# A change to a kernel

A Trainium2 kernel in Tile. Each change is traced through the code before it is run; then its result is given, and at the end why.

## The inputs

From the reference program:

~~~python
D_MODEL = 1024
BATCH = 1
SEQ = 256
DEPTH = 2
CTX_LEN = 256
GRID_W = 64
HEAD_DIM = 64
ATTN_WIDTH = D_MODEL // 2
SGU_WIDTH = D_MODEL // 4
FOURIER_WIDTH = D_MODEL // 4
MIX_WIDTH = ATTN_WIDTH + SGU_WIDTH + FOURIER_WIDTH
N_Q_HEADS = ATTN_WIDTH // HEAD_DIM
N_KV_HEADS = N_Q_HEADS // 4
KV_WIDTH = N_KV_HEADS * HEAD_DIM
SGU_HEAD_DIM = 64
N_SGU_HEADS = SGU_WIDTH // SGU_HEAD_DIM
FOURIER_GROUP_DIM = 64
N_FOURIER_GROUPS = FOURIER_WIDTH // FOURIER_GROUP_DIM
IN_WIDTH = ATTN_WIDTH + 2 * KV_WIDTH + 2 * SGU_WIDTH + FOURIER_WIDTH
Q_END = ATTN_WIDTH
K_END = Q_END + KV_WIDTH
V_END = K_END + KV_WIDTH
U_END = V_END + SGU_WIDTH
G_END = U_END + SGU_WIDTH
WINDOW = 128
BLOCK = 128
CHUNK = 128
D_FF = 4 * D_MODEL
ROPE_THETA = 10000.0
EPS = 1e-6
NEG_INF = -1e30
DEPTH_2 = 1
PLE_DIM = 256
LRU_WIDTH = D_MODEL
LRU_BLOCKS = 8
LRU_BLOCK = LRU_WIDTH // LRU_BLOCKS
CONV_WIDTH = 4
LRU_C = 8.0
LRU_A_MIN = 0.9
LRU_A_MAX = 0.999
GLA_HEADS = 4
GLA_RANK = 16
GLA_TAU = 16.0
def setup_inputs(seed=0):
    out = dict(first_inputs(seed))
    for name, value in second_inputs(seed + 1).items():
        if name != "x":
            out[name + "_2"] = value
    return out
def setup_inputs(seed=0):
    import zlib
    import numpy as np
    out = dict(_drawn_inputs(seed))
    spreads = {}
    factors = {'sink': 8.0,
     'b_sgu': 7.235,
     'g_sgu': 36.945,
     'ln2_g_2': 8.696,
     'ln2_b_2': 8.138,
     'w_ple_gate_2': 23.648,
     'b_ple_gate_2': 200.0,
     'p_2': 5.972,
     'w_ple_2': 5.931}
    for name, (base, spread) in spreads.items():
        noise = np.random.default_rng([zlib.crc32(name.encode()), seed]).standard_normal(out[name].shape)
        drawn = base * np.exp(spread * noise) if base else spread * noise
        out[name] = __import__('jax').numpy.asarray(drawn.astype(out[name].dtype))
    for name, factor in factors.items():
        out[name] = (out[name] * factor).astype(out[name].dtype)
    return out
~~~

## The kernel

This version passes the check below. Parts that the changes do not touch are left out, as marked.

~~~python
import math
from contextlib import ExitStack
import numpy as np
import concourse.bass as bass
import concourse.tile as tile
from concourse import mybir
from concourse._compat import with_exitstack
F32 = mybir.dt.float32
F32R = mybir.dt.float32r
U8 = mybir.dt.uint8
U32 = mybir.dt.uint32
I32 = mybir.dt.int32
AF = mybir.ActivationFunctionType
ALU = mybir.AluOpType
AX = mybir.AxisListType
PSUM = bass.MemoryType.PSUM
P = 128
D = 1024
S = 256
T = 512
KC = 8
NE = 32
CAP = 64
EPS = 1e-6
EPS5 = 1e-5
ALPHA = 2.0 ** 0.25
XS = (256, 512, 1)
CS = (0, 256, 0)
ORDER = ("kv small q a2 t2 a3 t2 a0 t2 a1 t2 t1 u t1 g t2 f dft sx fx sc fc m1x m2x m0x m1c m2c m0c ox oc",
         "small q kv a2 t2 a3 t2 t1 u t1 g t2 f dft sx fx m1x m2x m0x ox")
BIG = 16
LEVELS = (64, 32, 16, 8, 4, 2, 1)
PRM = {}
# ... lines 34 to 41 left out
NPRM = _off
def constants():
# ... lines 44 to 66 left out
    col = np.tile(np.arange(64), 4).astype(f)
# ... lines 68 to 91 left out
    out["iota"] = np.concatenate([np.tile(np.arange(S), (P, 1)), np.arange(P)[:, None]], 1).astype(f)
    return out
def cols(v):
    v = np.asarray(v)
    return v.reshape(-1, P).T
def kmajor(w, n):
    k, m = w.shape
    return np.ascontiguousarray(w.reshape(k // P, P, m // n, n).transpose(2, 1, 0, 3))
def layout(i):
    A = {}
# ... lines 102 to 106 left out
    def put(name, blocks):
        o, n = PRM[name]
        prm[:, o:o + n] = np.concatenate(blocks, 1)
# ... lines 110 to 134 left out
    A["b_sgu"] = i["b_sgu"]
    w2 = i["w_in_2"][0]
    sp = np.cumsum([0, 1024, 1024, 512, 512, 1024, 1024, 16, 1024, 1024])
    seg = [w2[:, sp[n]:sp[n + 1]] for n in range(9)]
    A["w_in2"] = np.concatenate([kmajor(seg[n], 256) for n in (2, 3, 0, 4, 1, 7, 8, 5)])
    A["w_glr"] = np.ascontiguousarray(seg[6].reshape(KC, P, 16).transpose(1, 0, 2))
# ... lines 141 to 156 left out
def bcast(ap, parts):
    return bass.AP(tensor=ap.tensor, offset=ap.offset, ap=[[0, parts]] + list(ap.ap))
class Emit:
    def __init__(self, tc, A, out, cap=CAP):
        self.tc, self.nc, self.A, self.out, self.cap = tc, tc.nc, A, out, cap
        self.flip = 0
    def run(self):
        with ExitStack() as top:
            tc = self.tc
            self.turn = 0
            self.w1 = self.ring(top, "w1", 4, "right")
            self.rings = [self.w1] * 4
            self.cst = top.enter_context(tc.tile_pool(name="cst", bufs=1, side="left"))
            with ExitStack() as sx:
                self.xp = sx.enter_context(tc.tile_pool(name="xp", bufs=1, side="left"))
                self.load_consts()
                with ExitStack() as s1:
                    self.tm = s1.enter_context(tc.tile_pool(name="tm1", bufs=2, side="left"))
                    self.c1 = s1.enter_context(tc.tile_pool(name="c1", bufs=1, side="left"))
                    self.yp = s1.enter_context(tc.tile_pool(name="yp", bufs=3, side="left"))
                    self.wh = s1.enter_context(tc.tile_pool(name="wh1", bufs=3, side="left"))
                    self.ps = s1.enter_context(tc.tile_pool(name="ps1", bufs=2, space=PSUM))
                    self.hp = s1.enter_context(tc.tile_pool(name="hp", bufs=2, side="left"))
                    self.block1()
                self.keep = top.enter_context(tc.tile_pool(name="keep", bufs=1, side="right"))
                self.h1 = self.keep.tile([P, 2, D], F32, name="h1")
                self.io = self.const("iota", [P, S + 1], pool=self.keep)
                self.bu = self.const("b_up", [P, 512], pool=self.keep)
                self.oh0 = self.keep.tile([P, 2, 64], F32, name="oh0")
                s2, s5 = ExitStack(), ExitStack()
                self.late = s2.enter_context(tc.tile_pool(name="late", bufs=1, side="right"))
                self.tm = s2.enter_context(tc.tile_pool(name="tm2", bufs=2, side="right"))
                self.pg = top.enter_context(tc.tile_pool(name="pg", bufs=2, space=PSUM))
                self.ps = s2.enter_context(tc.tile_pool(name="ps2", bufs=3, space=PSUM))
                self.wh = s5.enter_context(tc.tile_pool(name="wh2", bufs=3, side="right"))
                with ExitStack() as s3:
                    self.b2 = s3.enter_context(tc.tile_pool(name="b2", bufs=1, side="left"))
                    self.block2()
            self.w2 = self.ring(top, "w2", 9, "left")
            yp = s5.enter_context(tc.tile_pool(name="y2", bufs=1, side="right"))
            self.y2 = [yp.tile([P, KC, S], F32R, name="y" + e) for e in ("hi", "lo")]
# ... lines 198 to 200 left out
            s5.close()
            self.w3 = self.ring(top, "w3", 5, "left")
            self.tick(5)
            self.block2_end()
# ... lines 205 to 209 left out
    def ring(self, st, name, n, side):
        pool = st.enter_context(self.tc.tile_pool(name=name, bufs=n, side=side))
        return pool
    def const(self, name, shape, dt=F32, pool=None, q=None):
        t = (pool or self.cst).tile(shape, dt, name="c_" + name)
        (q or self.nc.scalar).dma_start(t, self.A[name])
        return t
    def load_consts(self):
        nc, A, cst = self.nc, self.A, self.cst
        self.xT = self.xp.tile([P, KC, T], F32, tag="x", name="xT")
# ... lines 220 to 222 left out
        self.ones = cst.tile([P, P], F32, name="ones")
        nc.vector.memset(self.ones, 1.0)
        self.nhalf = cst.tile([P, 1], F32, name="nhalf")
        nc.vector.memset(self.nhalf, -0.5)
        self.rk = cst.tile([P, 2, NE], F32, name="rk")
        self.G = cst.tile([P, 2, NE], F32, name="G")
        self.GT = cst.tile([NE, S], F32, name="GT")
        self.sp = cst.tile([P, 8], F32, name="sp")
        self.cnt = cst.tile([1, 1], I32, name="cnt")
        self.cum = cst.tile([P, NE], F32, name="cum")
        self.ex = cst.tile([P, NE], F32, name="ex")
        self.num = cst.tile([P, NE], F32, name="num")
        self.perm = cst.tile([P, NE], F32, name="perm")
        self.pi = cst.tile([1, NE], I32, name="pi")
    def block1(self):
        nc, A = self.nc, self.A
        def load(st):
            nc.sync.dma_start(self.xT[:, :, st[0]:st[1]], A["xt"][:, :, st[0]:st[1]])
        def normed(st):
            self.xsum(st)
            R = self.spread(self.rs(self.xs[st[2]], 1.0 / D, EPS))
            x = self.ytile("xn")
            for k in range(KC):
                nc.vector.tensor_mul(x[:, k, :], self.xT[:, k, st[0]:st[1]], R[:, :S])
            return x
# ... lines 248 to 264 left out
    def pr(self, name, n=None, l=0):
        o, w = PRM[name]
        n = n or w
        return self.prm[:, o + l * n:o + l * n + n]
    def mm(self, out, lhsT, rhs, start=True, stop=True):
        self.nc.tensor.matmul(out, lhsT, rhs, start=start, stop=stop)
    def tr(self, out, in_):
        k = in_.shape[0]
        self.nc.tensor.transpose(out, in_, self.ident[:k, :k])
    def add(self, out, a, b):
        self.flip ^= 1
        (self.nc.vector if self.flip else self.nc.gpsimd).tensor_add(out, a, b)
    def bank(self, tag="mm", bufs=None, shape=(P, 512)):
        return self.ps.tile(list(shape), F32, tag=tag, name=tag, bufs=bufs)
    def aux(self):
        return self.bank("aux", 3)
    def gbank(self):
        return self.pg.tile([P, 512], F32, tag="g", name="g")
    def slot(self, pool=None):
        if pool is None:
            pool = self.rings[self.turn % len(self.rings)]
            self.turn += 1
        return pool.tile([P, 2048], F32, tag="raw", name="raw")
    def load(self, src, pool=None):
        raw = self.slot(pool)
        dst = raw
        if len(src.shape) == 3:
            dst = raw.rearrange("p (a b) -> p a b", a=src.shape[1])
        self.nc.sync.dma_start(dst, src)
        return raw
    def weight(self, src, cut):
        raw = self.load(src).rearrange("p (k n) -> p k n", n=src.shape[2])
        k, n = src.shape[1:]
        out = []
        for j in range(2):
            r = raw[:, j * k // 2:(j + 1) * k // 2, :] if cut == 0 else raw[:, :, j * n // 2:(j + 1) * n // 2]
            shape = [P] + list(r.shape[1:])
            hi = self.wh.tile(shape, F32R, tag="whi", name="whi")
            lo = self.wh.tile(shape, F32R, tag="wlo", name="wlo")
# ... lines 304 to 307 left out
    def split(self, f, hi, lo):
        self.nc.scalar.activation(hi, f, AF.Copy)
        self.nc.gpsimd.tensor_sub(lo, f, hi.bitcast(F32))
    def gemm_t(self, out, w, m, h, c0, c1, ks=range(KC), first=True, last=True):
        (wh, wl), (hh, hl) = w, h
        ks = list(ks)
        for i, k in enumerate(ks):
            a, b = wh[:, i, m * P:m * P + P], wl[:, i, m * P:m * P + P]
            self.mm(out, a, hh[:, k, c0:c1], first and i == 0, False)
            self.mm(out, a, hl[:, k, c0:c1], False, False)
            self.mm(out, b, hh[:, k, c0:c1], False, last and i == len(ks) - 1)
    def gemm_2(self, outs, w, h, c0, c1):
        for k in range(KC):
            for p, (wh, wl) in zip(outs, w):
                self.mm(p, wh[:, k, :], h[0][:, k, c0:c1], k == 0, False)
                self.mm(p, wh[:, k, :], h[1][:, k, c0:c1], False, False)
                self.mm(p, wl[:, k, :], h[0][:, k, c0:c1], False, k == KC - 1)
    def gemm_r(self, out, w, h, t0):
        hh, hl = h
        nk = w[0][0].shape[1]
        for j in range(2):
            wh, wl = w[j]
            for i in range(nk):
                k = j * nk + i
                a, b = hh[:, k, t0:t0 + P], hl[:, k, t0:t0 + P]
                self.mm(out, a, wh[:, i, :], k == 0, False)
                self.mm(out, a, wl[:, i, :], False, False)
                self.mm(out, b, wh[:, i, :], False, k == 2 * nk - 1)
    def htiles(self, n=T):
        hi = self.hp.tile([P, KC, n], F32R, tag="H", name="hhi")
        lo = self.hp.tile([P, KC, n], F32R, tag="H", name="hlo")
        return hi, lo
    def ytile(self, name):
        return self.yp.tile([P, KC, S], F32, tag="Y", name=name)
    def cols(self, sums, n=S):
        nt = n // P
        pa = self.aux()
        for q, parts in enumerate(sums):
            for t in range(nt):
                for j, s in enumerate(parts):
                    self.mm(pa[:, q * nt + t:q * nt + t + 1], s[:, t * P:t * P + P], self.ones[:, 0:1], j == 0,
                            j == len(parts) - 1)
        return pa[:, 0:nt * len(sums)]
    def rs(self, src, scale, eps):
        r = self.tm.tile([P, 4], F32, tag="r", name="r", bufs=6)[:, :src.shape[1]]
        self.nc.vector.tensor_scalar(r, src, scale, eps, op0=ALU.mult, op1=ALU.add)
        self.nc.gpsimd.tensor_tensor(r, r, self.nhalf.to_broadcast(list(r.shape)), op=ALU.pow)
        return r
    def rstd(self, parts, n, scale, eps):
        return self.spread(self.rs(self.cols([parts], n), scale, eps))
    def spread(self, r, pb=None):
        if pb is None:
            pb = self.aux()
        for t in range(r.shape[1]):
            self.tr(pb[:, t * P:t * P + P], r[:, t:t + 1].to_broadcast([P, P]))
        return pb
    def square(self, acc, src, n=2):
        nc = self.nc
        k = len(acc)
        if k < n:
            s = self.tm.tile([P, S], F32, tag="acc", name="sacc", bufs=4)
# ... lines 369 to 371 left out
        q = self.tm.tile([P, S], F32, tag="sq", name="sq", bufs=3)
# ... lines 373 to 376 left out
    def xsum(self, st):
        acc = []
        for k in range(KC):
            self.square(acc, self.xT[:, k, st[0]:st[1]])
        self.nc.vector.tensor_copy(self.xs[st[2]], self.cols([acc[:2]]))
    def pre(self, l, n, st, h, R, ks=range(KC)):
# ... lines 383 to 386 left out
        for k in ks:
            t = self.tm.tile([P, S], F32, tag="nf", name="nf")
# ... lines 389 to 393 left out
            if k % 2:
                f = self.tm.tile([P, S], F32, tag="nt", name="f")
# ... lines 396 to 399 left out
    def affine(self, l, n, st, h, x):
        nc = self.nc
        c0, c1, r = st
        g, sh = self.der[l][:, n], self.mod[l][:, 24 * n:24 * n + 8]
        for k in range(KC):
            a, b, hi = g[:, k, r:r + 1], sh[:, k, r:r + 1], h[0][:, k, c0:c1]
            f = self.tm.tile([P, S], F32, tag="nf", name="f")
            nc.scalar.activation(hi, x[:, k, :], AF.Identity, scale=a, bias=b)
            nc.vector.tensor_scalar(f, x[:, k, :], a, b, op0=ALU.mult, op1=ALU.add)
            (nc.gpsimd if k % 2 else nc.vector).tensor_sub(h[1][:, k, c0:c1], f, hi.bitcast(F32))
    def feed(self, sums, l, n, st, k, y, src, more=True):
# ... lines 411 to 414 left out
        if first:
            sums += [self.tm.tile([P, S], F32, tag="acc", name="sum%d" % i, bufs=4) for i in range(3 if more else 1)]
        q = [s if first else self.tm.tile([P, S], F32, tag="sq", name="sq", bufs=3) for s in sums]
# ... lines 418 to 425 left out
    def chain(self, st, y, sums, h=None, nxt=None):
        nc = self.nc
        c0, c1, r = st
        c = self.tm.tile([P, 3, 2], F32, tag="c", name="c")[:, :len(sums)]
# ... lines 430 to 432 left out
        if nxt:
            v = self.tm.tile([P, 2], F32, tag="r", name="v", bufs=6)
# ... lines 435 to 440 left out
        for k in range(KC):
            t = self.tm.tile([P, S], F32, tag="nt", name="nt")
# ... lines 443 to 447 left out
    def ada_setup(self):
        nc, cst = self.nc, self.c1
        sg = cst.tile([P, KC, 2], F32, name="sg")
        nc.scalar.activation(sg, self.cc, AF.Sigmoid)
        self.sil = cst.tile([P, KC, 32], F32, name="sil")
        nc.vector.memset(self.sil, 0.0)
        nc.vector.tensor_mul(self.sil[:, :, 0:2], self.cc, sg)
        self.mod = [cst.tile([P, 48, 2], F32, name="mod%d" % l) for l in range(2)]
        self.xs = [cst.tile([P, 2], F32, name="xs%d" % r) for r in range(2)]
        self.der = [cst.tile([P, 4, KC, 2], F32, name="der%d" % l) for l in range(2)]
    def ada(self, l, *gs):
        nc = self.nc
        for g in gs:
# ... lines 461 to 468 left out
            ev = self.tm.tile([P, T], F32, tag="ev", name="adev", bufs=1)
# ... lines 470 to 481 left out
    def tick(self, n=1):
        for _ in range(n):
            next(self.todo, None)
    def ada_fin(self, l, n):
        nc = self.nc
        name, sec = (("g_pre_mix", 1), ("g_pre_ff", 4), ("g_post_mix", 2), ("g_post_ff", 5))[n]
        gb = self.pr(name, 8, l)[:, :, None].to_broadcast([P, KC, 2])
        nc.vector.scalar_tensor_tensor(self.der[l][:, n], self.mod[l][:, 8 * sec:8 * sec + 8, :],
                                       1.0 if n < 2 else 0.0, gb, op0=ALU.add, op1=ALU.mult)
    def layer(self, l, streams, wkv=None):
        tc, nc, A, h = self.tc, self.nc, self.A, self.h
        with tc.tile_pool(name="mx%d" % l, bufs=1, side="left") as mx:
            m = {}
            for st in streams:
                m[st[2]] = self.ytile("mT")
            self.mixers(l, mx, h, m, wkv, ORDER[l])
        self.ff(l, streams)
    def mixers(self, l, mx, h, m, wkv, order):
# ... lines 500 to 502 left out
        qT = mx.tile([P, 4, T], F32, name="qT")
        kT = mx.tile([P, T], F32, name="kT")
        vt = mx.tile([P, 4, P], F32, name="vt")
        uT = mx.tile([P, 2, T], F32, name="uT")
        gt = mx.tile([P, 4, 256], F32, name="gt")
        ft = mx.tile([P, 4, 256], F32, name="ft")
        sk = mx.tile([P, 8], F32, name="sk")
        am = mx.tile([P, 896], F32, name="am")
        def small():
            nc.sync.dma_start(sk, bcast(A["sink"][l], P))
            nc.sync.dma_start(am, A["amask"])
        tick = self.tick
        def rope(dst):
            pr = self.aux()
            self.mm(pr[:, :256], self.rotT, dst)
            t1 = self.tm.tile([P, S], F32, tag="nt", name="rt")
            t2 = self.tm.tile([P, S], F32, tag="nf", name="rt2")
            nc.gpsimd.tensor_mul(t1, dst, self.rope[:, 0, :])
            nc.vector.tensor_mul(t2, pr[:, :256], self.rope[:, 1, :])
            nc.gpsimd.tensor_add(dst, t1, t2)
        def kv():
            w = wkv or self.weight(A["w_in"][l, 0], 1)
            vT = self.tm.tile([P, T], F32, tag="ev", name="vT", bufs=1)
# ... lines 526 to 550 left out
        def u():
            w = self.weight(A["w_in"][l, 3], 1)
            for j in range(2):
                p = self.bank()[:, :T - c0]
                self.gemm_t(p, w[j], 0, h, c0, T)
                nc.scalar.activation(uT[:, j, c0:T], p, AF.Gelu_apprx_tanh)
        def g():
            w = self.weight(A["w_in"][l, 4], 0)
            for t in range(c0 // P, 4):
                p = self.bank()[:, :256]
                self.gemm_r(p, w, h, t * P)
                nc.scalar.activation(gt[:, t, :], p, AF.Gelu_apprx_tanh)
        def f():
            w = self.weight(A["w_in"][l, 5], 0)
            for t in range(c0 // P, 4):
                p = self.bank()[:, :256]
                self.gemm_r(p, w, h, t * P)
                nc.vector.tensor_copy(ft[:, t, :], p)
        def dft():
            s = self.slot()
            nc.sync.dma_start(s[:, 0:1280], A["dft"])
            nc.sync.dma_start(s[:, 1280:1792].rearrange("p (h q) -> p h q", h=4), A["w_sgu"][l])
            for hd in range(4):
                q = hd % 2
                nc.sync.dma_start(s[64 * q:64 * q + 64, 1792 + P * (hd // 2):1920 + P * (hd // 2)],
                                  bcast(A["b_sgu"][l, hd], 64))
            self.dft = s
        def fourier(st):
            s = self.dft
            self.fourier(st, ft, s[:, 0:1024].rearrange("p (t n) -> p t n", t=2),
                         s[:, 1024:1280].rearrange("p (t n) -> p t n", t=2), m[st[2]])
        def sgu(st):
            s = self.dft
            self.sgu(mx, st, gt, uT, s[:, 1280:1792].rearrange("p (h q) -> p h q", h=4),
                     s[:, 1792:2048].rearrange("p (h q) -> p h q", h=2), self.pr("g_sgu", 2, l), m[st[2]])
        def out(st):
            y, sums = self.ytile("yT"), []
            for c in range(4):
                w = self.weight(A["w_out"][l, c], 1)
                for j in range(2):
                    p = self.bank()[:, :S]
                    self.gemm_t(p, w[j], 0, h, st[0], st[1])
                    self.feed(sums, l, 2, st, 2 * c + j, y, p)
            self.chain(st, y, sums, h, (l, 1))
# ... lines 595 to 607 left out
    def attend(self, mx, t, qT, kT, vt, sk, am, m):
# ... lines 609 to 613 left out
        for g in range(4):
# ... lines 615 to 617 left out
            s = mx.tile([P, 2, 512], F32, tag="s", name="s", bufs=2)
            z = mx.tile([P, 16], F32, tag="z", name="z", bufs=2)
# ... lines 620 to 639 left out
            if g % 2 == 0:
                pT = mx.tile([P, 8, 2, P], F32, tag="pT", name="pT", bufs=2)
# ... lines 642 to 660 left out
    def sgu(self, mx, st, gt, uT, ws, bs, gs, mT):
# ... lines 662 to 664 left out
        z = mx.tile([P, 8], F32, name="gst", tag="gst", bufs=2)
        for t in range(2):
            sq = self.tm.tile([P, 256], F32, tag="nf", name="gsq")
# ... lines 668 to 673 left out
        for hp in range(2):
# ... lines 675 to 679 left out
            tmp = self.tm.tile([P, S], F32, tag="nt", name="st")
# ... lines 681 to 684 left out
    def fourier(self, st, ft, dft_s, dft_c, mT):
        nc = self.nc
        for c in range(2):
            p = self.bank()
            for t in range(2):
                self.mm(p, ft[:, st[0] // P + t, c * P:c * P + P], dft_s[:, t, :], t == 0, t == 1)
            a = self.tm.tile([P, T], F32, tag="ev", name="fa", bufs=1)
            nc.scalar.activation(a, p, AF.Copy)
            p2 = self.bank()[:, :S]
            self.mm(p2, dft_c[:, 0, :], a[:, 0:256], True, False)
            self.mm(p2, dft_c[:, 1, :], a[:, 256:512], False, True)
            nc.vector.tensor_copy(mT[:, 6 + c, :], p2)
    def merge(self, l, mT, st, h, a, b):
        nc = self.nc
        gm = self.pr("g_mix", 8, l)
        c0, c1, _ = st
        acc = []
        for k in range(a, b):
            self.square(acc, mT[:, k, :])
        R = self.rstd(acc[:2], S, 1.0 / ((b - a) * P), EPS)
        for k in range(a, b):
            f = self.tm.tile([P, S], F32, tag="nf", name="nf")
            nc.vector.scalar_tensor_tensor(f, mT[:, k, :], gm[:, k:k + 1], R[:, 0:S], op0=ALU.mult, op1=ALU.mult)
            self.split(f, h[0][:, k, c0:c1], h[1][:, k, c0:c1])
    def ff(self, l, streams):
        tc, nc, A, h = self.tc, self.nc, self.A, self.h
        NG = 8
        both = len(streams) == 2
        lo, hi = (0, T) if both else (256, T)
        with tc.tile_pool(name="ffp%d" % l, bufs=2, side="left") as fp:
            at = {}
            def atile(g):
                if g not in at:
                    at[g] = (fp.tile([P, 4, T], F32R, tag="ah", name="ah"),
                             fp.tile([P, 4, T], F32R, tag="al", name="al"))
                return at[g]
            def up(g, c0, c1):
                ah, al = atile(g)
                n = c1 - c0
                for c in range(2):
# ... lines 725 to 728 left out
                    for j in range(2):
# ... lines 730 to 735 left out
                        r = fp.tile([P, T], F32, tag="rl", name="rl")[:, :n]
                        f = fp.tile([P, T], F32, tag="rf", name="rf")[:, :n]
# ... lines 738 to 786 left out
    def block2(self):
        tc, nc, A, bp = self.tc, self.nc, self.A, self.b2
        sm = self.const("smask", [P, 2, S], pool=bp)
        wg = self.const("w_glr", [P, KC, 16], pool=bp)
        gw = bp.tile([16, 512], F32, tag="E", name="gw")
        nc.scalar.dma_start(gw, A["gla_w"])
        x = self.xT[:, :, 256:512]
        def b4(name, bufs=1):
            return bp.tile([P, 4, S], F32, tag=name, name=name, bufs=bufs)
# ... lines 796 to 803 left out
        for k in range(KC):
            self.mm(pg[:16, :S], wg[:, k, :], x[:, k, :], k == 0, k == KC - 1)
        gl = self.tm.tile([16, S], F32, tag="nt", name="gl")
        nc.scalar.activation(gl, pg[:16, :S], AF.Copy)
# ... lines 808 to 813 left out
        xc = self.xp.tile([P, KC, S], F32, tag="x", name="xc")
        ya = self.ya = self.late.tile([P, KC, S], F32, name="ya")
# ... lines 816 to 830 left out
        lw = bp.tile([P, 2, 8, P], F32, tag="b8", name="lw", bufs=2)
        nc.scalar.dma_start(lw, A["lru_w"])
        cw, cb = self.pr("conv_w"), self.pr("conv_b")
        def conv(m, p):
            xp = bp.tile([P, S + 4], F32, tag="xp", name="xp", bufs=2)
            nc.gpsimd.memset(xp[:, 0:4], 0.0)
            nc.scalar.activation(xp[:, 4:], p, AF.Copy)
            o = xc[:, m, :]
            nc.vector.tensor_scalar(o, xp[:, 1:1 + S], cw[:, m:m + 1], cb[:, m:m + 1], op0=ALU.mult, op1=ALU.add)
            for j in range(1, 4):
                nc.vector.scalar_tensor_tensor(o, xp[:, 1 + j:1 + j + S], cw[:, 8 * j + m:8 * j + m + 1], o,
                                               op0=ALU.mult, op1=ALU.add)
        proj(conv, 4)
        self.lru(b4, lw, xc, ya)
        v = bp.tile([P, 2, D], F32, tag="b8", name="v", bufs=2)
# ... lines 846 to 868 left out
    def block2_gates(self):
        nc, ya, o = self.nc, self.ya, self.o
        def times(y, f):
            def evac(m, p):
                t = self.tm.tile([P, S], F32, tag="nt", name="tt")
                nc.scalar.activation(t, p, f)
                nc.vector.tensor_mul(y[:, m, :], y[:, m, :], t)
            return evac
        def step(evac):
            for c in range(4):
                self.proj(lambda m, p: evac(2 * c + m, p), 1)
                self.tick()
# ... lines 881 to 884 left out
        def silu(m, p):
            t = self.tm.tile([P, S], F32, tag="nt", name="sg")
            nc.scalar.activation(t, p, AF.Sigmoid)
            u = self.tm.tile([P, S], F32, tag="nf", name="su")
            nc.vector.tensor_mul(u, p, t)
            nc.gpsimd.tensor_mul(u, o[:, m, :], u)
            nc.vector.tensor_add(u, ya[:, m, :], u)
            self.split(u, yh[:, m, :], yl[:, m, :])
        step(silu)
        t = self.tm.tile([1, 4], F32, tag="r", name="ex", bufs=6)
        nc.scalar.activation(t[:, 0:1], self.ident[0:1, 0:1], AF.Exp)
    def ahead(self):
        w1, w2, w3, w4 = (lambda: self.w1), (lambda: self.w2), (lambda: self.w3), (lambda: self.w4)
        pools = iter([w2] * 9 + [w1] * 4 + [w3] * 5 + [w4] * 2 + [w2] * 4)
        self.W = {0: ([], []), 1: ([], [])}
        for _ in range(7):
            yield
        for e in range(2):
            for k in range(KC):
                self.W[e][0].append(self.up_chunk(NE - 1 - e, k, next(pools)()))
                yield
            for c in range(4):
                self.W[e][1].append(self.dn_chunk(NE - 1 - e, c, next(pools)()))
                yield
    def hsplit(self, name):
        return tuple(self.late.tile([P, KC, S], F32R, tag="H", name=name + e, bufs=2) for e in ("hi", "lo"))
    def block2_out(self):
        nc, A = self.nc, self.A
        yh, yl = self.y2
        xt = self.h1
        for nh in range(2):
            pt = [self.bank(), self.bank()]
            for kh in range(2):
                w = self.weight(A["w_out2"][kh, nh], 0)
                if nh == 1 and kh == 1:
                    self.tick(4)
                for t in range(2):
                    for j in range(2):
                        for i in range(2):
                            k = 4 * kh + 2 * j + i
                            a, b = yh[:, k, t * P:t * P + P], yl[:, k, t * P:t * P + P]
                            self.mm(pt[t], a, w[j][0][:, i, :], k == 0, False)
                            self.mm(pt[t], a, w[j][1][:, i, :], False, False)
                            self.mm(pt[t], b, w[j][0][:, i, :], False, k == KC - 1)
            for t in range(2):
                d = xt[:, t, 512 * nh:512 * nh + 512]
                nc.vector.scalar_tensor_tensor(d, d, ALPHA, pt[t], op0=ALU.mult, op1=ALU.add)
    def block2_end(self):
        nc, lp, xt = self.nc, self.late, self.h1
        hT = lp.tile([P, KC, S], F32, tag="H", name="h1T", bufs=2)
# ... lines 935 to 937 left out
        g, be = self.pr("ln1_g"), self.pr("ln1_b")
# ... lines 939 to 953 left out
    def norm_tok(self, out, src):
        nc = self.nc
        z = self.tm.tile([P, 16], F32, tag="bn", name="bn", bufs=2)
        for j in range(2):
            nc.vector.bn_stats(z[:, 6 * j:6 * j + 6], src[:, 512 * j:512 * j + 512])
        mv = z[:, 12:14]
        nc.vector.bn_aggr(mv, z[:, 0:12].rearrange("p (a b) -> p a b", b=6))
        r = z[:, 14:15]
        nc.vector.tensor_scalar(r, mv[:, 1:2], EPS5, None, op0=ALU.add)
        nc.gpsimd.tensor_tensor(r, r, self.nhalf, op=ALU.pow)
        nc.vector.tensor_scalar(out, src, mv[:, 0:1], r, op0=ALU.subtract, op1=ALU.mult)
    def gla(self, b4, q, k, b64, b128, v):
        nc, bp = self.nc, self.b2
        gf = bp.tile([P, len(LEVELS), P], F32, tag="K", name="gf", bufs=4)
        nc.scalar.dma_start(gf, self.A["gmask"])
        gm = bp.tile([P, len(LEVELS), P], U8, name="gm")
        nc.gpsimd.tensor_copy(gm, gf)
        S0 = [bp.tile([P, 4, P], F32, name="S%d" % t) for t in range(2)]
        S1 = bp.tile([P, 4, P], F32, name="S10")
        def scores(out, a, b, tj, ti):
            for hd in range(4):
                self.mm(out[:, hd * P:hd * P + P], a[:, hd, tj * P:tj * P + P], b[:, hd, ti * P:ti * P + P])
# ... lines 976 to 981 left out
        QK = [(b4("K", 4), b4("K", 4)) for _ in range(2)]
        for n, L in enumerate((128,) + LEVELS):
# ... lines 984 to 997 left out
            Q, K = QK[n % 2]
# ... lines 999 to 1015 left out
        o = self.o = self.late.tile([P, KC, S], F32, name="o")
# ... lines 1017 to 1029 left out
        for hp in range(2):
            R = self.rstd([acc[:, 2 * hp:2 * hp + 2, :].rearrange("p a b -> p (a b)")], 512, 1.0 / 256, EPS5)
# ... lines 1032 to 1062 left out
    def decay(self):
        nc = self.nc
        lam = self.pr("lam")
        z = self.tm.tile([P, 64], F32, tag="ev", name="lam", bufs=1)
        e, w, w2, s, mn = (z[:, 8 * i:8 * i + 8] for i in range(5))
        nc.scalar.activation(e, lam, AF.Abs)
        nc.scalar.activation(e, e, AF.Exp, scale=-1.0)
        nc.vector.tensor_scalar(w, e, 2.0, None, op0=ALU.add)
        nc.vector.reciprocal(w, w)
        nc.vector.tensor_mul(w, w, e)
        nc.vector.tensor_mul(w2, w, w)
        nc.vector.tensor_scalar(s, w2, 1.0 / 19, 1.0 / 17, op0=ALU.mult, op1=ALU.add)
        for m in (15, 13, 11, 9, 7, 5, 3, 1):
            nc.vector.tensor_mul(s, s, w2)
            nc.vector.tensor_scalar(s, s, 1.0 / m, None, op0=ALU.add)
        nc.vector.tensor_mul(s, s, w)
        nc.vector.tensor_scalar(mn, lam, 0.0, 8.0, op0=ALU.min, op1=ALU.mult)
        nc.vector.scalar_tensor_tensor(self.sp, s, 16.0, mn, op0=ALU.mult, op1=ALU.subtract)
    def router(self, bp, hT):
# ... lines 1082 to 1084 left out
        io = bp.tile([P, NE], F32, name="iorev")
        nc.vector.tensor_scalar(io, self.io[:, 0:NE], -1.0, float(NE - 1), op0=ALU.mult, op1=ALU.add)
        br = bp.tile([P, NE], F32, name="brow")
        nc.scalar.dma_start(br, bcast(A["b_router"][0], P))
        lg = bp.tile([P, 2, NE], F32, name="lg")
        ix = bp.tile([P, 2, 8], U32, name="ix")
        xf = bp.tile([P, 2, 8], F32, name="xf")
        M = bp.tile([P, 2, NE], F32, name="M")
        m8 = self.m8 = self.keep.tile([P, 2, 8], F32, name="m8")
        oh = self.oh = self.keep.tile([P, 2, 4, NE], F32, name="ohr")
# ... lines 1095 to 1122 left out
    def gates(self, mp, pt):
        nc, m8, oh, G = self.nc, self.m8, self.oh, self.G
        g4 = mp.tile([P, 2, 8], F32, tag="g4", name="g4", bufs=1)
# ... lines 1126 to 1135 left out
    def order(self, mp):
        nc, rk, G, num, perm, io = self.nc, self.rk, self.G, self.num, self.perm, self.io
        z = mp.tile([P, 512], F32, tag="gc", name="oz", bufs=1)
        u = mp.tile([P, 512], F32, tag="uc", name="ou", bufs=1).bitcast(U32)
        both, tmp = (z[:, 160 * i:160 * i + 160].rearrange("p (a e) -> p a e", e=NE) for i in range(2))
        at, n, c8, val = z[:, 320:352], z[:, 352:384], z[:, 384:392], z[:, 392:402].rearrange("p (a b) -> p a b", b=5)
# ... lines 1142 to 1171 left out
    def up_chunk(self, e, k, pool=None):
        return self.load(self.A["w_up"][e][k * P:k * P + P, :], pool)
    def dn_chunk(self, e, c, pool=None):
        return self.load(self.A["w_down"][e][2 * c * P:2 * c * P + 2 * P, :].rearrange("(i p) d -> p i d", p=P), pool)
    def start(self, sel):
        pu = [self.gbank() for g in range(2)]
        for g in range(2):
            for h in range(2):
                self.mm(pu[g][64 * h:64 * h + self.cap, :], sel(2 * g + h).to_broadcast([P, self.cap]), self.bu, True, False)
        return pu
    def moe(self, st):
        tc, nc, A, C = self.tc, self.nc, self.A, self.cap
        mp = st.enter_context(tc.tile_pool(name="moe", bufs=2, side="right"))
        mc = st.enter_context(tc.tile_pool(name="moec", bufs=1, side="right"))
        pa = st.enter_context(tc.tile_pool(name="pacc", bufs=1, space=PSUM))
        ps = st.enter_context(tc.tile_pool(name="pmoe", bufs=2, space=PSUM))
        self.ps = ps
        self.tm = mp
        w1, w2, w3, w4 = self.w1, self.w2, self.w3, self.w4
        self.rings, self.turn = [w2] * 5 + [w1] * 4 + [w3] * 5 + [w4] * 2 + [w2] * 4, 0
        def aux():
            return ps.tile([P, 512], F32, tag="aux", name="aux", bufs=2)
        io, bu = self.io, self.bu
        W = {e: (up.__getitem__, dn.__getitem__) for e, (up, dn) in self.W.items()}
        acc = [[pa.tile([P, 512], F32, name="acc%d%d" % (t, hh)) for hh in range(2)] for t in range(2)]
        g1, b1 = self.pr("ln1_g"), self.pr("ln1_b")
        rows = self.const("rows", [40, P], pool=mc)
        def row(i, h):
            p = aux()
            for k in range(4):
                j = 8 * i + 4 * h + k
                self.mm(p[:, k * P:k * P + P], self.ident[:40, j:j + 1].to_broadcast([40, P]), rows)
            return p
        def gather(rk, n, out):
            w = n * C
            oh = mp.tile([P, 2, 4 * C], F32, tag="oh", name="oh", bufs=1)[:, :, :w]
# ... lines 1208 to 1211 left out
            xg = mp.tile([P, KC, 256], F32, tag="xg", name="xg")[:, :, :w]
            out.append(xg)
            for k in range(0, KC, 2):
                p = aux()
                for j in range(2):
                    for t in range(2):
                        self.mm(p[:, j * w:j * w + w], self.h1[:, t, (k + j) * P:(k + j) * P + P], oh[:, t, :],
                                t == 0, t == 1)
                a, b = slice(k, k + 1), slice(k + 1, k + 2)
                nc.scalar.activation(xg[:, k, :], p[:, 0:w], AF.Identity, scale=g1[:, a], bias=b1[:, a])
                nc.vector.tensor_scalar(xg[:, k + 1, :], p[:, w:2 * w], g1[:, b], b1[:, b], op0=ALU.mult, op1=ALU.add)
                yield
        def gathered(rk, n):
            out = []
            for _ in gather(rk, n, out):
                pass
            return out[0]
        def block(sets, W, sel, first=False, last=False, out=None, mid=None):
            up, dn = W
            gTs, aTs = [], []
            for rk, G, xg, o in sets:
                pu = sel if type(sel) is list else self.start(sel)
                for k in range(KC):
                    wk = up(k)
                    for g in range(2):
                        for h in range(2):
                            self.mm(pu[g][64 * h:64 * h + C, :], xg[:, k, o:o + C],
                                    wk[:, g * D + h * 512:g * D + h * 512 + 512], False, k == KC - 1)
                go = mp.tile([P, 2, 2, 64], F32, tag="go", name="go", bufs=1)
                pg = aux()
                if C < 64:
                    nc.gpsimd.memset(go, 0.0)
                for t in range(2):
                    nc.vector.tensor_scalar(go[:, t, :, :C], io[:, None, 0:C].to_broadcast([P, 2, C]),
                                            rk[:, t, :], G[:, t, :], op0=ALU.is_equal, op1=ALU.mult)
                    self.tr(pg[:, t * P:t * P + P], go[:, t].rearrange("p a b -> p (a b)"))
                gT = mp.tile([P, S], F32, tag="gT", name="gT")
                nc.scalar.activation(gT, pg[:, 0:S], AF.Copy)
                gTs.append(gT)
                gc = mp.tile([P, 512], F32, tag="gc", name="gc", bufs=1)
                sg = mp.tile([P, 512], F32, tag="sg", name="sg", bufs=1)
                uc = mp.tile([P, 512], F32, tag="uc", name="uc", bufs=1)
                if C < 64:
                    for z in (gc, uc):
                        nc.gpsimd.memset(z, 0.0)
                for h in range(2) if C < 64 else (0,):
                    sl = slice(64 * h, 64 * h + C) if C < 64 else slice(0, P)
                    nc.vector.tensor_scalar(gc[sl], pu[0][sl, :], 7.0, None, op0=ALU.min)
                    nc.vector.tensor_scalar(uc[sl], pu[1][sl, :], 7.0, -7.0, op0=ALU.min, op1=ALU.max)
                nc.scalar.activation(sg, gc, AF.Sigmoid, scale=1.702)
                nc.vector.scalar_tensor_tensor(uc, uc, 1.0, gc, op0=ALU.add, op1=ALU.mult)
                nc.vector.tensor_mul(uc, uc, sg)
                if mid:
                    mid()
                p = aux()
                for c in range(4):
                    self.tr(p[:, c * P:c * P + P], uc[:, c * P:c * P + P])
                aT = mp.tile([P, 4, 2, 64], F32, tag=("aT", "gc")[len(aTs)], name="aT", bufs=1)
                nc.scalar.activation(aT.rearrange("p c h s -> p (c h s)"), p, AF.Copy)
                aTs.append(aT)
            pds = [aux() for _ in sets]
            for k in range(KC):
                wk = dn(k // 2) if k % 2 == 0 else wk
                for aT, pd in zip(aTs, pds):
                    for h in range(2):
                        self.mm(pd[64 * h:64 * h + 64, :], aT[:, k % 4, k // 4, :],
                                wk[:, (k % 2) * D + 512 * h:(k % 2) * D + 512 * h + 512], k == 0, k == KC - 1)
            for gT, pd in zip(gTs, pds):
                y = mp.tile([P, 512], F32, tag="sg", name="y", bufs=1)
                nc.vector.tensor_copy(y, pd)
                for t in range(2):
                    po = acc[t]
                    if out is not None:
                        po = [self.gbank() for h in range(2)]
                    for h in range(2):
                        self.mm(po[h], gT[64 * h:64 * h + 64, t * P:t * P + P], y[64 * h:64 * h + 64, :], first, last)
                        if out is not None:
                            d = out[:, t, 512 * h:512 * h + 512]
                            nc.vector.tensor_add(d, d, po[h])
        def ahead(e):
            ev = nc.values_load(self.pi[0:1, e:e + 1], engines=[mybir.EngineType.SP], min_val=0, max_val=NE - 1)
            up, dn = [self.up_chunk(ev, k) for k in range(KC)], [self.dn_chunk(ev, c) for c in range(4)]
            W[e] = up.__getitem__, dn.__getitem__
        def rest():
            num = mc.tile([P, 4], F32, name="num")
            ctr, ei, exi, off = (num[:, i:i + 1] for i in range(4))
            w, b = mc.tile([P, NE], F32, name="wsel"), mc.tile([P, NE], F32, name="bsel")
            rg = mc.tile([P, 2, 2], F32, name="rg")
            sel = mc.tile([P, 4], F32, name="sel")
            idx = mc.tile([1, 1], I32, name="idx")
            nc.vector.memset(ctr, 0.0)
            exm = mc.tile([P, NE], F32, name="exm")
            nc.vector.tensor_copy(exm, self.ex)
            nc.vector.tensor_scalar(exm[:, BIG:BIG + 1], exm[:, BIG:BIG + 1], -1.0, None, op0=ALU.add)
            def pick(out, src):
                nc.vector.tensor_mul(b, src, w)
                nc.vector.tensor_reduce(out, b, axis=AX.X, op=ALU.add)
            def item():
                nc.vector.tensor_scalar(b, self.ex, ctr, None, op0=ALU.is_gt)
                nc.vector.scalar_tensor_tensor(w, self.cum, ctr, b, op0=ALU.is_gt, op1=ALU.subtract)
                pick(ei, self.perm)
                nc.vector.tensor_copy(idx, ei[0:1, :])
                pick(exi, exm)
                nc.vector.tensor_sub(off, ctr, exi)
                nc.vector.tensor_scalar(off, off, 1.0, float(C), op0=ALU.add, op1=ALU.mult)
                for t in range(2):
                    pick(rg[:, 0, t:t + 1], self.rk[:, t, :])
                    pick(rg[:, 1, t:t + 1], self.G[:, t, :])
                nc.vector.tensor_scalar(rg[:, 0, :], rg[:, 0, :], off, None, op0=ALU.subtract)
                for q in range(4):
                    nc.vector.tensor_scalar(sel[:, q:q + 1], ei, float(NE * q), io[:, S:S + 1], op0=ALU.add,
                                            op1=ALU.is_equal)
            item()
            num_items = nc.values_load(self.cnt[0:1, 0:1], min_val=0, max_val=4 * S // (C + 1))
            with tc.For_i(0, num_items, 1):
                ev = nc.values_load(idx[0:1, 0:1], engines=[mybir.EngineType.SP], min_val=0, max_val=NE - 1)
                rk = rg[:, 0, :, None]
                block([(rk, rg[:, 1, :, None], gathered(rk, 1), 0)], (lambda k: self.up_chunk(ev, k, w2), lambda c: self.dn_chunk(ev, c, w2)),
                      lambda q: sel[:, q:q + 1], True, True, x2)
                nc.vector.tensor_scalar(ctr, ctr, 1.0, None, op0=ALU.add)
                item()
        def tail():
            wl, pt = self.slot(), self.slot()[:, 0:2 * S].rearrange("p (k s) -> p k s", k=2)
            nc.sync.dma_start(wl, A["w_ple"].rearrange("p a b -> p (a b)"))
            nc.sync.dma_start(pt, A["p_t"])
            r0, r1, pw = (self.slot(w3) for _ in range(3))
            x2 = self.slot(w4).rearrange("p (t d) -> p t d", t=2)
            nc.sync.dma_start(r1[:NE, 0:D], A["b_down"])
            nc.sync.dma_start(r1[0:1, D:2 * D], A["rows"][32:40, :].rearrange("(o a) b -> o (a b)", o=1))
            pw = pw.rearrange("p (t d) -> p t d", t=2)
            self.rings = [w2] * 9 + [w1] * 4 + [w3] * 2 + [w4]
            yield
            for h in range(2):
                s = slice(512 * h, 512 * h + 512)
                for i in range(2):
                    p = row(i, h)
                    for t in range(2):
                        if i == 0:
                            nc.vector.scalar_tensor_tensor(x2[:, t, s], self.h1[:, t, s], ALPHA, p, op0=ALU.mult, op1=ALU.mult)
                        else:
                            nc.vector.scalar_tensor_tensor(x2[:, t, s], p, ALPHA, x2[:, t, s], op0=ALU.mult, op1=ALU.add)
            for t in range(2):
                for h in range(2):
                    self.mm(acc[t][h], self.GT[:, t * P:t * P + P], r1[:NE, 512 * h:512 * h + 512], False, False)
            for t in range(2):
                for h in range(2):
                    p = aux()
                    for k in range(2):
                        self.mm(p, pt[:, k, t * P:t * P + P], wl[:, k * D + 512 * h:k * D + 512 * h + 512], k == 0, k == 1)
                    nc.scalar.activation(pw[:, t, 512 * h:512 * h + 512], p, AF.Copy)
            rw = (r0[:, 0:D], r0[:, D:2 * D])
            for i in range(2):
                for h in range(2):
                    nc.scalar.activation(rw[i][:, 512 * h:512 * h + 512], row(2 + i, h), AF.Copy)
            yield rw, r1[0:1, D:2 * D], pw, x2
        p = aux()
        for t in range(2):
            for h in range(2):
                self.mm(p[64 * h:64 * h + 64, :], self.oh0[:, t, :], self.h1[:, t, 512 * h:512 * h + 512], t == 0, t == 1)
        r = mp.tile([P, 512], F32, tag="sg", name="r", bufs=1)
        nc.scalar.activation(r[:, 0:256], p[:, 0:256], AF.Copy)
        nc.vector.tensor_copy(r[:, 256:512], p[:, 256:512])
        p = aux()
        for c in range(4):
            self.tr(p[:, c * P:c * P + P], r[:, c * P:c * P + P])
        xg = mp.tile([P, KC, 256], F32, tag="xg", name="xg")[:, :, :C]
        for k in range(KC):
            i = P * (k % 4) + 64 * (k // 4)
            a = slice(k, k + 1)
            if k % 2:
                nc.vector.tensor_scalar(xg[:, k, :], p[:, i:i + C], g1[:, a], b1[:, a], op0=ALU.mult, op1=ALU.add)
            else:
                nc.scalar.activation(xg[:, k, :], p[:, i:i + C], AF.Identity, scale=g1[:, a], bias=b1[:, a])
        self.gates(mp, aux())
        self.order(mp)
        sp = mc.tile([P, 4, NE], F32, name="sp")
        for q in range(4):
            nc.vector.tensor_scalar(sp[:, q, :], self.perm, float(NE * q), io[:, S:S + 1], op0=ALU.add, op1=ALU.is_equal)
        rb = mc.tile([P, 2, 1], F32, name="rb")
        nc.vector.tensor_scalar(rb, self.rk[:, :, BIG:BIG + 1], -float(C), None, op0=ALU.add)
        nx, e0 = [], 0
        for e in range(NE):
            sets = [(self.rk[:, :, e:e + 1], self.G[:, :, e:e + 1], xg, (e - e0) * C)]
            if e == BIG:
                sets.append((rb, sets[0][1], xb, 0))
            if e == 0:
                more = gather(self.rk[:, :, 1:4], 3, nx)
            elif e % 4 == 1 and e + 3 < NE:
                more = gather(self.rk[:, :, e + 3:e + 7], 4, nx)
            steps = 4 if e == 0 else (0, 2, 1, 1)[e % 4]
            def mid():
                for _ in range(steps):
                    next(more, None)
            block(sets, W.pop(e), (lambda q: sp[:, q, e:e + 1]) if e else self.pu, e == 0, e == NE - 1, mid=mid)
            if e == 0 or e % 4 == 3 and e + 1 < NE:
                xg, e0 = nx[0], e + 1
                nx = []
            if e == 0:
                self.tick(4)
            elif e < NE - 1:
                ahead(e + 1)
            if e == NE - 2:
                wg = [[self.slot() for nh in range(2)] for kh in range(2)]
                for kh in range(2):
                    for nh in range(2):
                        nc.sync.dma_start(wg[kh][nh], A["w_gate"][kh, nh].rearrange("p a b -> p (a b)"))
            if e == BIG - 1:
                xb = gathered(rb, 1)
            if e == NE - 4:
                last = tail()
                next(last)
            elif e == NE - 3:
                rw, bg, pw, x2 = next(last)
        rest()
        pz = [[self.gbank() for h in range(2)], [aux() for h in range(2)]]
        hT = [mp.tile([P, KC, 256], F32, tag="xg", name="h2T")[:, :, 0:P] for t in range(2)]
        for h in range(2):
            self.mm(pz[0][h], self.ones[0:1, :], bg[:, 512 * h:512 * h + 512], True, False)
        for t in range(2):
            n = x2[:, t, :]
            for h in range(2):
                s = slice(512 * h, 512 * h + 512)
                nc.vector.tensor_add(n[:, s], n[:, s], acc[t][h])
            self.norm_tok(n, n)
        for t in range(2):
            n = x2[:, t, :]
            for c in range(2):
                p = pa.tile([P, 512], F32, name="acc%d%d" % (t, c))
                for b in range(4):
                    self.tr(p[:, b * P:b * P + P], n[:, (4 * c + b) * P:(4 * c + b) * P + P])
                for b in range(4):
                    k = 4 * c + b
                    nc.scalar.activation(hT[t][:, k, :], p[:, b * P:b * P + P], AF.Identity,
                                         scale=self.pr("ln2_g")[:, k:k + 1], bias=self.pr("ln2_b")[:, k:k + 1])
            nc.gpsimd.tensor_mul(n, n, rw[0])
            nc.gpsimd.tensor_add(n, n, rw[1])
        for h in range(2):
            self.mm(pz[1][h], self.ones[0:1, :], bg[:, 512 * h:512 * h + 512], True, False)
        for t in range(2):
            for h in range(2):
                p = pz[t][h]
                for k in range(KC):
                    self.mm(p, hT[t][:, k, :], wg[k // 4][h][:, (k % 4) * 512:(k % 4) * 512 + 512], False, k == KC - 1)
                s = slice(512 * h, 512 * h + 512)
                z = mp.tile([P, 512], F32, tag=("sg", "uc")[h], name="z", bufs=1)
                nc.scalar.activation(z, p, AF.Sigmoid)
                nc.vector.tensor_mul(z, z, pw[:, t, s])
                nc.vector.tensor_add(z, z, x2[:, t, s])
                nc.sync.dma_start(self.out[t * P:t * P + P, s], z)
def kernel(**inputs):
    import concourse.bacc as _bacc
    from concourse.bass_utils import run_bass_kernel_spmd as _run
    arrays = layout({k: np.asarray(v) for k, v in inputs.items()})
    nc = _bacc.Bacc("TRN2", target_bir_lowering=False, num_devices=1)
    A = {n: nc.dram_tensor(n, a.shape, mybir.dt.from_np(a.dtype), kind="ExternalInput").ap() for n, a in arrays.items()}
    out = nc.dram_tensor("out", (S, D), F32, kind="ExternalOutput").ap()
    with tile.TileContext(nc) as tc:
        Emit(tc, A, out).run()
    r = _run(nc, [arrays], core_ids=[0])
    return r.results[0]["out"].reshape(1, S, D)
~~~

## The check

Each version is built for the chip and then run in the instruction-level simulator with its race detector on. The run must end, and the outputs must be finite and agree with the reference within bounds. A version can fail by a data race, a semaphore race, a deadlock, NaN or inf, wrong values, a read of memory that it has not written, or a refusal by the build. The simulator fills memory that was never written with NaN and refuses most reads of bytes that still belong to an earlier tile. Tile gives a tile its slot at its first write; tiles of one tag take their slots in the order in which the code first writes them, while other ready work may be reordered; a deadlock over slots is found when the kernel is built.

## Change 1, to the kernel above

~~~diff
--- before.py
+++ after.py
@@ -1411,7 +1411,7 @@
             elif e < NE - 1:
                 ahead(e + 1)
             if e == NE - 2:
-                wg = [[self.slot() for nh in range(2)] for kh in range(2)]
+                wg = [[self.slot((w3, w1, w1, w1)[2 * kh + nh]) for nh in range(2)] for kh in range(2)]
                 for kh in range(2):
                     for nh in range(2):
                         nc.sync.dma_start(wg[kh][nh], A["w_gate"][kh, nh].rearrange("p a b -> p (a b)"))
~~~

### Trace

1. The diff has one hunk, in `moe` under `if e == NE - 2`. `self.slot()` becomes `self.slot((w3, w1, w1, w1)[2 * kh + nh])`. It names the pool of the four `wg` tiles, tag `raw`, [P, 2048] F32, and stops `self.turn` from advancing there. The DMAs, shapes and reads are unedited.

2. Names and legality. `w1, w2, w3, w4 = self.w1, self.w2, self.w3, self.w4` stands earlier in `moe`, so both pools are bound. For (kh, nh) = (0,0), (0,1), (1,0), (1,1) the index is 0, 1, 2, 3, all inside the tuple. `slot(pool)` skips the turn for a given pool and returns `pool.tile([P, 2048], F32, tag="raw", ...)`, so the tile shape is the same. No SBUF is added.

3. Which pools did the old line give? In `moe` the ring list has 5+4+5+2+4 = 20 entries. `ahead(2)` to `ahead(29)` are 28 calls of 12 slots, so the turn is 336, and 336 mod 20 = 16. `tail` takes `wl` and `pt` at indices 16 and 17, both w2, and the turn is 338. The list then becomes `[w2] * 9 + [w1] * 4 + [w3] * 2 + [w4]`, 16 entries, and 338 mod 16 = 2.

4. `ahead(30)` takes indices 2 to 13: up0 to up6 in w2, up7 in w1, dn0 to dn2 in w1, dn3 in w3. The turn is 350, index 14. `ahead(31)` takes w3 (up0), w4 (up1), w2 for up2 to up7 and dn0 to dn2, and w1 (dn3). The turn is 362, index 10. The old `wg` therefore took w1, w1, w1, w3. The new one takes w3, w1, w1, w1: the same count from each pool, with only the tile-to-pool pairing permuted.

5. Does w3 have room for `wg[0][0]`? Its five slots hold, by first write: `r1` (e = 28), dn3 of expert 30, `pw` and `r0` (second step of `tail`, e = 29), then up0 of expert 31. Tiles of expert 29 were last read in block 29. `r0`, `r1` (through `bg`) and `pw` live to the end. dn3 of 30 is last read at k = 6, 7 of the down loop in `block` for e = 30, which precedes this hunk in code. That slot comes free without needing any `wg` tile, so the first `wg` DMA waits only for block 30.

6. Does w1 have room for three? It holds up7, dn0, dn1, dn2 of expert 30, all read by block 30. dn3 of expert 31 is written before `wg` and takes one; `wg[0][1]`, `wg[1][0]` and `wg[1][1]` take the other three. No fifth live tile is asked for.

7. Could the new DMA order on SP make a cycle? The first `wg` DMA now may wait on the end of block 30, where formerly a w1 one came first. Everything block 31 needs, the loads of `ahead(31)`, stands ahead of it on SP, and block 30 needs loads still earlier. Nothing on the path from block 30 back to SP passes through `wg`, so the cost is at most some delay.

8. Is the turn read afterwards? In `rest` the loads use `self.up_chunk(ev, k, w2)` and `self.dn_chunk(ev, c, w2)`, both explicit. No `self.slot()` or ring load follows in `moe`. The unadvanced turn has no reader.

9. Are the values right? The DMA writes `wg[kh][nh]` from `A["w_gate"][kh, nh]`, and the matmul reads `wg[k // 4][h]` with columns `(k % 4) * 512`. Both use the list, not the pool, so each tile still holds its own block. The DMA-to-matmul order is a tracked tile dependency; on the DMA side the Trainium skill says data is landed only at the full semaphore increment, which is what such a wait uses.

10. The ring creation of w4 and part of `gather` are left out, but neither decides anything here. Weighing: no fault was found. The riskiest new access is the DMA into `wg[0][0]` in w3, over the slot of dn3 of expert 30; it is closed by block 30's last read coming before the hunk and by the release dependency. The forecast is that the version will pass.

Verdict before the run: it passes the check (chance of passing: 96 in 100).

### Result

The version passed the check.

## Why change 1 passed

A near version deadlocked:

~~~text
DeadlockException: Deadlock detected!
Tile raw_16613 (needed by I-16553, BassTileLoopBlock from kernel.py::1326) is waiting for a slot of tag 'raw' (without tag= or offset=, a tile's tag is its name) of pool 'w2' (bufs=9); only 2 of that tag's slots are held (by raw_16415, raw_16416), but this control-flow block can't start until as many are free as its body uses.
If the tiles on a line above must be live at the same time, raise bufs= for their tag or give some of them another tag.
  line 1468, in kernel: with tile.TileContext(nc) as tc:
~~~

From that version to this one:

~~~diff
--- before.py
+++ after.py
@@ -1412,5 +1412,5 @@
                 ahead(e + 1)
             if e == NE - 2:
-                wg = [[self.slot((w2, w2, w1, w1)[2 * kh + nh]) for nh in range(2)] for kh in range(2)]
+                wg = [[self.slot((w3, w1, w1, w1)[2 * kh + nh]) for nh in range(2)] for kh in range(2)]
                 for kh in range(2):
                     for nh in range(2):
~~~

The risk is in w2, at the `tc.For_i` loop in `rest()`. Its body loads eight `self.up_chunk(ev, k, w2)` and four `self.dn_chunk(ev, c, w2)` tiles, twelve tiles of tag `raw` in a pool built by `self.ring(top, "w2", 9, "left")`. The message states the rule: a control-flow block cannot start until as many slots are free as its body uses. With twelve tiles on nine slots, likely all nine must be free.

The near version had `(w2, w2, w1, w1)`. `wg[0][0]` and `wg[0][1]` sat in w2, and their readers, the matmuls on `wg[k // 4][h]`, stand after `rest()`. Only seven slots could come free, so the loop never started. The two holders `raw_16415` and `raw_16416` are likely these tiles.

`(w3, w1, w1, w1)` leaves no w2 tile alive across the loop: `wl` and `pt` are last read in the second step of `tail`, and expert 31's w2 chunks in its own block, before the loop. w3 then keeps `r1`, `r0`, `pw` and one `wg`, four of five slots; w1 keeps three `wg` of four. The loop loads from neither. The deadlock is found while building, so it gives no program for a chip.

The trace in hindsight. The forecast was right. Steps 4 to 6 carried it: recounting gives the old choice w1, w1, w1, w3 and the new w3, w1, w1, w1, so neither puts `wg` in w2, and w1 and w3 have room. The trace missed the place that breaks most easily: step 8 quotes the explicit w2 loads in `rest` only to show the turn has no reader, and does not ask whether nine w2 slots are free at the loop. Step 10 names the DMA into `wg[0][0]` instead. The result settles the doubts of steps 5 to 7 about slot cycles. Step 10 leaves w4's unprinted size aside, which the edit does not touch.

To carry over. When a tile is moved to another pool and is still read after a dynamic loop, check whether that loop's body allocates from the same pool and tag: the slots it uses must be free before it starts, so count tiles alive across it.
